# A change to a kernel

A Trainium2 kernel in raw Bass. Each change is traced through the code before it is run; then its result is given, and at the end why.

## The inputs

From the reference program:

~~~python
D_MODEL = 1024
BATCH = 1
SEQ = 512
DEPTH = 2
N_MIXERS = 2
S5_GROUP = 16
S5_GROUPS = D_MODEL // S5_GROUP
S5_STATE = 64
N_HEADS = 16
HEAD_DIM = D_MODEL // N_HEADS
IDX_HEADS = 8
IDX_DIM = 64
TOPK_MAX = 256
Q_BLOCK = 128
ROPE_THETA = 10000.0
D_FF = ((8 * D_MODEL // 3 + 255) // 256) * 256
N_S5 = (DEPTH + 1) // 2
N_DSA = DEPTH // 2
DSA_PROJ = 3 * D_MODEL + IDX_HEADS * IDX_DIM + IDX_DIM + IDX_HEADS
EPS = 1e-6
DEPTH_2 = 1
HEAD_DIM_2 = 64
MEM_LEN = 256
NORM_EPS = 1e-6
NEG = -1e30
SCALE = HEAD_DIM_2 ** -0.5
A_HEADS = 4
A_CONFIGS = ((128, 1), (512, 4), (2048, 16))
B_HEADS = 4
SB_BLOCK = 128
C_HEADS = 4
C_KV_HEADS = 2
C_WINDOW = 128
D_HEADS = 4
MOBA_BLOCK = 256
MOBA_TOPK = 3
MOBA_QCHUNK = 16
BAND_BLOCK = 128
REL_BUCKETS = 32
REL_MAX_DIST = 2048
A_BIAS_LO = 0
C_BIAS_LO = A_HEADS
D_BIAS_LO = A_HEADS + C_HEADS
REL_HEADS = A_HEADS + C_HEADS + D_HEADS
X_HEADS = 4
X_HEAD_DIM = 64
X_W = X_HEADS * X_HEAD_DIM
X_SCALE = X_HEAD_DIM ** -0.5
def setup_inputs(seed=0):
    out = dict(first_inputs(seed))
    for name, value in second_inputs(seed + 1).items():
        if name != "x":
            out[name + "_2"] = value
    return out
def setup_inputs(seed=0):
    import zlib
    import numpy as np
    out = dict(_drawn_inputs(seed))
    spreads = {}
    factors = {'s5_lambda_re': 8.0,
     'dsa_q_norm': 8.0,
     'dsa_k_norm': 8.0,
     'g_mix_2': 3.471,
     'g_group_2': 4.552,
     'sinks_2': 8.0,
     'g_cross_2': 8.0,
     'g_mem_2': 8.0,
     'g_mlp_2': 4.118,
     'g_final_2': 2.745}
    for name, (base, spread) in spreads.items():
        noise = np.random.default_rng([zlib.crc32(name.encode()), seed]).standard_normal(out[name].shape)
        drawn = base * np.exp(spread * noise) if base else spread * noise
        out[name] = jnp.asarray(drawn.astype(out[name].dtype))
    for name, factor in factors.items():
        out[name] = (out[name] * factor).astype(out[name].dtype)
    return out
~~~

## The kernel

This version passes the check below. Parts that the changes do not touch are left out, as marked.

~~~python
from contextlib import ExitStack
import numpy as np
import concourse.bass as bass
from concourse import mybir
F32 = mybir.dt.float32
F32R = mybir.dt.float32r
I32 = mybir.dt.int32
ALU = mybir.AluOpType
ACT = mybir.ActivationFunctionType
AX = mybir.AxisListType
P = 128
S = 512
D = 1024
TB = S // P
KT = D // P
# ... lines 16 to 20 left out
NC = S // CH
# ... lines 22 to 25 left out
HD = 64
NH = 16
NI = 8
TOPK = min(256, S // 4)
ROUNDS = TOPK // 8
DSA_W = 3 * D + NI * HD + HD + NI
# ... lines 32 to 39 left out
BIAS_W = S + P - 1
SLOT = 2048
GAINS = ["norm_mix0", "norm_mix1", "norm_ffn0", "norm_ffn1", "g_mix", "g_cross", "g_mem", "g_mlp", "g_group", "s5_d"]
def shape_constants():
# ... lines 44 to 47 left out
    ang = np.arange(S, dtype=f)[:, None] * inv[None, :]
# ... lines 49 to 81 left out
XO_SLOT = 112
# ... lines 83 to 85 left out
GLU_PANEL, FFN_PANEL, DSA_PANEL, WO_PANEL, VAB_PANEL = 0, [4, 16], 6, 14, 18
# ... lines 87 to 95 left out
def program(nc, w, out):
    with ExitStack() as ctx:
# ... lines 98 to 101 left out
        x_res = fixed("x_res", [P, TB, D])
        xT_hi = fixed("xT_hi", [P, KT, S], F32R)
        xT_lo = fixed("xT_lo", [P, KT, S], F32R)
        raw = fixed("raw", [P, 2, SLOT])
        w_hi = fixed("w_hi", [P, 2, SLOT], F32R)
        w_lo = fixed("w_lo", [P, 2, SLOT], F32R)
        arena = fixed("arena", [P, 2 * FT * S])
        spare = fixed("spare", [P, 3072])
        ident = fixed("ident", [P, P])
# ... lines 111 to 135 left out
        w_idx = fixed("w_idx", [P, TB, NI])
# ... lines 137 to 139 left out
        PS = ctx.enter_context(nc.psum_tensor("PS", [P, 8, 512], F32))
        KB = 1024
        region_at = {n: nc.lookup_mloc(t).addr for n, t in (
            ("arena", arena), ("spare", spare), ("x_hi", xT_hi), ("x_lo", xT_lo), ("w_hi", w_hi), ("w_lo", w_lo), ("raw", raw),
            ("x_res", x_res), ("rope", rope), ("rope_q", rope_q), ("rope_k", rope_k))}
        def place(name, where, at, shape, dt=F32):
            return nc.alloc_sbuf_tensor_at(name, shape, dt, offset=region_at[where] + at)
        u = place("u", "arena", 0, [NC, G, CH, GH])
        y = place("y", "arena", 0, [NC, NB, CH, P])
        xp = place("xp", "arena", 32 * KB, [NC, CH, D])
# ... lines 150 to 157 left out
        pw_r = place("pw_r", "spare", 0, [P, G, CH + 1])
        pw_i = place("pw_i", "spare", 2304, [P, G, CH + 1])
        pw_rs = place("pw_rs", "spare", 4608, [P, G, CH + 1])
        pw_is = place("pw_is", "spare", 6912, [P, G, CH + 1])
# ... lines 162 to 168 left out
        in_t = place("in_t", "w_hi", 0, [P, GB, 2, GP])
        taps = place("taps", "w_hi", 8 * KB, [P, GB, CH, GH])
        lag = place("lag", "w_hi", 12 * KB, [GH, GB, CH, GH])
        bar = place("bar", "w_lo", 0, [P, 2, G, GH])
        prod1 = place("prod1", "w_lo", 0, [P, G, NC // 4])
        prod2 = place("prod2", "w_lo", 4 * KB, [P, G, NC // 4])
        rot = place("rot", "rope_k", 0, [P, 3 * P + NC + GH])
        turns_i = place("turns_i", "w_lo", 0, [P, G // 2, NC], I32)
        turns = place("turns", "raw", 0, [P, G // 2, NC])
        v1 = place("v1", "w_lo", 0, [P, GB, NC])
        v2 = place("v2", "w_lo", 2 * KB, [P, GB, NC])
        glu_sg = place("glu_sg", "spare", 0, [P, 2, 256])
        glu_v = place("glu_v", "spare", 2 * KB, [P, 2, 256])
        z = place("z", "w_lo", 4 * KB, [P, GB, NC])
        cz = place("cz", "w_lo", 8 * KB, [P, GB, NC])
        sz = place("sz", "w_lo", 10 * KB, [P, GB, NC])
        states = place("states", "w_lo", 12 * KB, [P, GB, NC])
        skip = place("skip", "x_res", 0, [P, NB, GH])
        skip_v = place("skip_v", "x_res", 512, [P, NB])
        junk = place("junk", "arena", 16 * KB, [NC, D])
        g_row = place("g_row", "x_res", 8 * KB, [1, D])
        tmp_a = place("tmp_a", "x_res", 4 * KB, [P, GB, CH + 1, GH])
        taps_last = place("taps_last", "x_res", 4 * KB, [P, GB, CH, GH])
        FIRST_SLOTS = (GLU_SLOT + GLU_SLOTS, FFN_SLOT[0] + FT + 2 * len(FFN_DOWN), WO_SLOT + 4, HIN_SLOT)
        x_n = place("x_n", "arena", 0, [P, TB, D])
        x_out = place("x_out", "x_lo", 0, [P, TB, D])
        hT_hi = place("hT_hi", "arena", 0, [P, FT, S], F32R)
        hT_lo = place("hT_lo", "arena", FT * S * 4, [P, FT, S], F32R)
        gbuf = place("gbuf", "spare", 0, [P, 2, 2, 512])
        sq_junk = place("sq_junk", "spare", 8 * KB, [P, D])
        stage = place("stage", "arena", 0, [P, 2, TB, 512])
        qT = place("qT", "arena", 16 * KB, [P, KT, S])
        kT = place("kT", "arena", 32 * KB, [P, KT, S])
        v_dsa = place("v_dsa", "arena", 48 * KB, [P, TB, D])
        qiT = place("qiT", "arena", 64 * KB, [P, NI // 2, S])
        kiT = place("kiT", "arena", 72 * KB, [P, S])
# ... lines 205 to 210 stand in the diff
        BLK = [0, 0, 2 * P, 5 * P]
        score = place("score", "spare", 6 * KB, [P, 9 * P])
        ranked = place("ranked", "arena", 64 * KB, [P, 9 * P])
        chosen = place("chosen", "arena", 64 * KB + 36 * P, [P, 9 * P])
        equal = place("equal", "spare", 2 * KB, [P, 512])
        seen = place("seen", "spare", 4 * KB, [P, 512])
        probs = place("probs", "arena", 0, [P, 8, 512])
        probs_t = place("probs_t", "spare", 0, [P, 4, 512])
        taken = place("taken", "arena", 0, [P, 6, 512])
        stay = [place("stay0", "arena", 12 * KB, [P, 2, 512]), place("stay1", "spare", 8 * KB, [P, 2, 512])]
        o_stick = [place("o_stick0", "rope_k", 0, [P, S]), place("o_stick1", "arena", 86 * KB, [P, S])]
        squares = [place(f"squares{n}", where, at * KB, [P, S]) for n, (where, at) in enumerate((
            ("arena", 12), ("arena", 14), ("arena", 66), ("arena", 68), ("spare", 8), ("spare", 10), ("arena", 62), ("arena", 64)))]
        sum_rows = place("sum_rows", "spare", 0, [P, S])
        hqk = place("hqk", "arena", 16 * KB, [P, 16, S])
        v_ab = place("v_ab", "arena", 48 * KB, [P, TB, 512])
        v_cd = place("v_cd", "arena", 56 * KB, [P, TB, 384])
        bias = place("bias", "arena", 62 * KB, [P, NREL, S])
        basis = place("basis", "spare", 0, [BUCKETS + 3, BIAS_W])
        table = place("table", "spare", 3 * KB, [BUCKETS + 3, NREL])
        bias_v = place("bias_v", "spare", 4 * KB, [NREL, BIAS_W])
        bias_dram = nc.dram_tensor("bias_dram", (NREL, BIAS_W), F32, kind="Internal").ap()
        mem = place("mem", "w_hi", 0, [P, 2, D])
        mem_junk = place("mem_junk", "arena", 16 * KB, [P, D])
        mem_diag = place("mem_diag", "arena", 20 * KB, [P, 2, P])
        memT = place("memT", "w_lo", 8 * KB, [P, KT, MEM])
# ... lines 237 to 241 left out
        qxT = place("qxT", "arena", 66 * KB, [P, 2, S])
        g_last = place("g_last", "arena", 78 * KB, [P, D])
        w_raw = [sem("w_raw0"), sem("w_raw1")]
        w_rounded, w_split, w_used = sem("w_rounded"), sem("w_split"), sem("w_used")
        t_free, t_first = sem("t_free"), sem("t_first")
        n_free, n_ready = sem("n_free"), sem("n_ready")
# ... lines 248 to 338 left out
        HEAD_COLS = {"q0": 0, "q1": 512, "k0": D, "k1": D + 512, "v0": 2 * D, "v1": 2 * D + 512}
        def head_slot(name):
            return DSA_SLOT + 3 + 2 * HEADS.index(name)
        def head_panel(name):
            return DSA_PANEL + 2 + HEADS.index(name)
        def bank_freed(panel, tb):
            return TB + TB * panel + tb + 1
        @block.sync
        def _(sp):
# ... lines 348 to 365 left out
            def slot_free(g):
                sp.wait_ge(w_split, g - 1)
            def put(par, dst, src):
                sp.dma_start(dst, src).then_inc(w_raw[par], 16)
            def load_pair(par, a, b, n):
                v = raw[:, par, 0:KT * 2 * n].rearrange("p (k t n) -> p k t n", t=2, n=n)
                put(par, v[:, :, 0, :], a)
                put(par, v[:, :, 1, :], b)
            def load_rows(par, src, n):
                m = src.shape[1]
                v = raw[:, par, 0:m * n].rearrange("p (k n) -> p k n", n=n)
                put(par, v[:, 0:m // 2, :], src[:, 0:m // 2, :])
                put(par, v[:, m // 2:m, :], src[:, m // 2:m, :])
# ... lines 379 to 381 left out
            def glu_load(g, j, k):
                v = raw[:, g % 2, :].rearrange("p (k t n) -> p k t n", t=2, n=256)
                put(g % 2, v[:, :, 0, :], glu[:, k:k + 4, 256 * j:256 * j + 256])
                put(g % 2, v[:, :, 1, :], glu[:, k:k + 4, D + 256 * j:D + 256 * j + 256])
            for j in range(4):
                for k in range(0, KT, 4):
# ... lines 388 to 390 left out
                    if g == 0:
                        def table_copy(n):
                            side, gs = n // 2, slice(G // TABS * n, G // TABS * n + G // TABS)
                            of, to = slice(GP * side, GP * side + GP), slice(GP - GP * side, P - GP * side)
# ... lines 395 to 448 left out
            panel_loads(DSA_SLOT, w_in[:, :, 3 * D:3 * D + 512], 512)
            slot_free(DSA_SLOT + 2)
            load_rows((DSA_SLOT + 2) % 2, w_in[:, :, 3 * D + 512:DSA_W], DSA_W - 3 * D - 512)
# ... lines 452 to 503 left out
            load_rows(XO_SLOT % 2, tiles(w["w_xo_2"][0]), D)
            sp.dma_start(g_last[:, :], w["g_final_2"].rearrange("(a d) -> a d", a=1).broadcast_to([P, D])).then_inc(ld_last, 16)
# ... lines 506 to 525 left out
        def _(pool):
# ... lines 527 to 546 left out
            rsqrt(rstd[:, 32:34], ssq[:, 32:34], 2, 1.0 / D).then_inc(mem_rstd, 1)
            for half in range(2):
                rows = slice(CH // 2 * half, CH // 2 * half + CH // 2)
                pool.wait_ge(s5_sq, rows.stop)
                rsqrt(rstd[0:NC, rows], ssq[0:NC, rows], CH // 2, 1.0 / D, NC).then_inc(s5_rstd, 1)
            def split_rest(g, par):
                pool.wait_ge(w_rounded, g + 1)
                if isinstance(g, int) and g - 1 in FIRST_SLOTS:
                    pool.wait_ge(w_split, g)
                pool.tensor_tensor(w_lo[:, par, :], raw[:, par, :], f32(w_hi[:, par, :]), ALU.subtract).then_inc(w_split, 1)
# ... lines 557 to 583 left out
            def head_add(e):
                if e < TB:
                    pool.wait_ge(n_free, bank_freed(DSA_PANEL, e))
# ... lines 587 to 590 left out
            def key_rstd(n, panel, tb):
                if n < TB:
                    pool.wait_ge(n_free, bank_freed(panel, tb))
# ... lines 594 to 598 left out
            def query_rstd(tb):
                pool.wait_ge(n_free, bank_freed(head_panel("q1"), tb))
# ... lines 601 to 631 left out
            def invert_columns(units, u0):
                for e in range(len(units)):
                    c = slice(e % 8, e % 8 + 1)
# ... lines 635 to 664 left out
        def _(act):
            act.dma_start(ident[:, :], w["c_ident"]).then_inc(ld_const, 16)
# ... lines 667 to 688 left out
            act.activation(small[:, 1:3, :].rearrange("p a g -> p (a g)"), PS[:, 0, 0:2 * G], ACT.Copy).then_inc(s5_nat_sb, 1)
# ... lines 690 to 693 left out
            act.activation(b_n[:, :, :].rearrange("p g h -> p h g"),
                           PS[:, 1:3, :].rearrange("p b (h g) -> p (b h) g", g=G), ACT.Copy).then_inc(s5_nat_sb, 1)
            act.wait_ge(s5_nat, 3)
            act.activation(b_s[:, :, :].rearrange("p g h -> p h g"),
                           PS[:, 3:5, :].rearrange("p b (h g) -> p (b h) g", g=G), ACT.Copy).then_inc(s5_nat_sb, 1)
            act.wait_ge(gains_t, 1)
            act.activation(gains[:, :], PS[:, 0, 0:len(GAINS) * KT], ACT.Copy).then_inc(gains_sb, 1)
# ... lines 701 to 706 left out
            for m in range(2):
                act.activation(mem_diag[:, m, :], ident[:, :], ACT.Copy, scale=rstd[:, 32 + m:33 + m]).then_inc(mem_scale, 1)
            def mem_turned(i):
                act.wait_ge(mem_t, i + 1)
                for q in range(2):
                    k = 2 * i + q
                    ins = act.activation(memT[:, k, :], PS[:, 1 + i, MEM * q:MEM * q + MEM], ACT.Copy, scale=gains[:, 6 * KT + k:6 * KT + k + 1])
# ... lines 714 to 721 left out
            act.activation(b_s[:, 0:G // 2, :].rearrange("p g h -> p (g h)"), PS[:, 0, :], ACT.Copy)
            act.activation(b_s[:, G // 2:G, :].rearrange("p g h -> p (g h)"), PS[:, 7, :], ACT.Copy).then_inc(s5_bs, 1)
            square(4, 5)
            act.wait_ge(s5_nat, 4)
            act.activation(c_n[:, :, :].rearrange("p g h -> p (g h)"), PS[:, 5:7, :].rearrange("p b n -> p (b n)"), ACT.Copy).then_inc(s5_nat_sb, 1)
            act.wait_ge(s5_nat, 5)
            act.activation(c_s[:, :, :].rearrange("p g h -> p (g h)"), PS[:, 1:3, :].rearrange("p b n -> p (b n)"), ACT.Copy).then_inc(s5_nat_sb, 1)
            square(5, CH)
            def kv_copy(j):
                act.wait_ge(kv_done, j + 1)
                act.activation(kv_new[:, j, :], PS[:, 4 + 3 * j, :], ACT.Copy).then_inc(kv_sb, 1)
            act.wait_ge(s5_sq, CH)
            for s in range(CH):
# ... lines 735 to 737 left out
                act.activation(u[:, :, s, :], xp[:, s, :].rearrange("p (g h) -> p g h", h=GH), ACT.Copy,
# ... lines 739 to 743 left out
            def decay_out(b):
                if b >= 1:
                    act.wait_ge(s5_cz, b)
                act.activation(decay[:, :, 1:NC], r8[:, GB * b:GB * b + GB].unsqueeze(2).broadcast_to([P, GB, NC - 1]), ACT.Copy).then_inc(s5_dec, 1)
            def in_map_out(b):
# ... lines 749 to 751 left out
                act.activation(in_t[:, :, :, :], PS[:, 2:4, :].rearrange("p b (g r q) -> p (b g) r q", r=2, q=GP), ACT.Copy).then_inc(s5_int_sb, 1)
            def lag_out(b):
# ... lines 754 to 756 left out
                act.activation(lag[:, :, :, :].rearrange("p g t h -> p (g t h)"),
                               PS[0:GH, 0:2, :].rearrange("p b n -> p (b n)"), ACT.Copy).then_inc(s5_lag_sb, 1)
            def states_out(b):
# ... lines 760 to 762 left out
                act.activation(states[:, :, :].rearrange("p g c -> p (g c)"), PS[:, 5, :], ACT.Copy).then_inc(s5_x_sb, 1)
            def table(n):
                side, at = n // 2, G // TABS * (n % 2)
                rows, gs, of = slice(GP * side, GP * side + GP), slice(G // TABS * n, G // TABS * n + G // TABS), slice(at, at + G // TABS)
# ... lines 767 to 772 left out
            def round_slot(g, par, use):
                act.wait_ge(w_raw[par], use * 32)
                if not isinstance(g, int) or g >= 2:
                    act.wait_ge(w_used, g - 1)
                act.activation(w_hi[:, par, :], raw[:, par, :], ACT.Copy).then_inc(w_rounded, 1)
# ... lines 778 to 781 left out
            for q in range(8):
                act.wait_ge(s5_ut, q + 1)
                act.activation(uT[:, GB * q:GB * q + GB, :].rearrange("p g c -> p (g c)"), PS[:, TURN_BANKS[q], :], ACT.Copy).then_inc(s5_ut_sb, 1)
# ... lines 785 to 800 left out
            def turn_hi(j0, n, gain=None, width=S, dst=xT_hi, view=None, banks=4, k0=0, order=range(KT), at=0):
                for n_th in range(k0, n):
# ... lines 803 to 807 left out
                    act.activation(o, i, ACT.Copy, scale=1.0 if gain is None else gains[:, gain * KT + k:gain * KT + k + 1]).then_inc(x_hi_done, 1)
# ... lines 809 to 816 left out
            def norm_early(n, sem_x, value, cols=slice(0, 512)):
# ... lines 818 to 820 left out
            def square_row(n, tb, sem_x, value, cols=slice(512, D)):
                act.wait_ge(sem_x, value - (TB - 1 - tb))
                row_squares(2 * TB * n + TB + tb, tb, cols, tb)
            def right_row(n, tb):
                act.wait_ge(row_rstd, TB * n + tb + 1)
                act.activation(x_n[:, tb, 512:D], x_res[:, tb, 512:D], ACT.Copy, scale=rstd[:, tb:tb + 1]).then_inc(norm_right, 1)
            def norm_sq(n, sem_x, value, cols=slice(512, D)):
# ... lines 828 to 832 left out
            def half_hi(j0, gain, banks, i):
                act.wait_ge(turned, turns_until(j0) + i + 1)
                for q in range(2):
                    k, half = 2 * (i % 4) + q, slice(256 * (i // 4), 256 * (i // 4) + 256)
                    ins = act.activation(xT_hi[:, k, half], PS[:, banks[i], 256 * q:256 * q + 256], ACT.Copy,
# ... lines 838 to 858 left out
            def glu_gate(e):
                j, tb = divmod(e, TB)
                if tb < TB - 1:
                    act.wait_ge(n_ready, 3 * (GLU_PANEL + j) + tb + 1)
                else:
                    act.wait_ge(w_used, GLU_SLOT + 2 * j + 2)
                if e >= 2:
                    act.wait_ge(n_free, TB + e - 1)
# ... lines 867 to 872 left out
            norm_early(0, glu_done, 3 * TB, slice(0, 768))
            round_run(8, 1)
            last = (glu_done, 4 * TB, slice(768, D))
# ... lines 876 to 894 left out
            def ffn_act(layer):
# ... lines 896 to 906 left out
                norm_early(1 + 2 * layer, n_free, TB * (FFN_PANEL[layer] + 2))
                round_run(g0 + FT + 2 + m, m - 1)
                norm_halves(1 + 2 * layer, n_free, TB * (FFN_PANEL[layer] + 3), (2, 5)[layer] * KT, (1, 4)[layer],
                            (2 * PANEL_BANKS, FIRST_BANKS + LATE_BANKS)[layer], g0 + FT + 1 + 2 * m)
            ffn_act(0)
            def panel_wait(ni, tb, g_last_slot):
                if tb < TB - 1:
                    act.wait_ge(n_ready, 3 * ni + tb + 1)
                else:
                    act.wait_ge(w_used, g_last_slot + 1)
            def head_turned(pi, dst, at):
                for j in range(4):
                    act.wait_ge(head_t, 4 * pi + j + 1)
                    act.activation(dst[:, at + j, :], PS[:, j, :], ACT.Copy).then_inc(head_t_sb, 1)
            def head_square(name, tb):
                n = TB * ("q0", "q1", "k0", "k1").index(name) + tb
                if n >= 2:
                    prev = n - 2
                    act.wait_ge(n_free, bank_freed(head_panel(("q0", "q1", "k0", "k1")[prev // TB]), prev % TB))
                panel_wait(head_panel(name), tb, head_slot(name) + 1)
                act.activation(head_sq[:, n % 2, :], PS[:, 4 + tb, :], ACT.Square).then_inc(head_sq_done, 1)
            def key_scale(n):
                st = stage[:, (3 + n // TB) % 2, n % TB, :]
                if n < TB:
                    act.wait_ge(head_added, 3 * TB + n + 1)
                else:
                    act.wait_ge(n_free, bank_freed(head_panel("k1"), n - TB))
                act.wait_ge(head_rstd, n + 1)
                for h in range(8):
                    cols = slice(HD * h, HD * h + HD)
                    ins = act.activation(st[:, cols], st[:, cols], ACT.Copy, scale=head_rs[:, n % TB, h:h + 1])
                ins.then_inc(head_done, 1)
            def index_relu(e):
                n = P * (e // NI + 2)
                act.wait_ge(idx_dot, e + 1)
                act.activation(PS[:, e % 4, 0:n], PS[:, e % 4, 0:n], ACT.Relu, scale=HD ** -0.5).then_inc(idx_relu, 1)
# ... lines 943 to 949 stand in the diff
            g = head_slot("q0")
            head_turned(0, qiT, 0)
            act.wait_ge(ki_t, 1)
            act.activation(kiT[:, :], PS[:, 0, :], ACT.Copy).then_inc(ki_t_sb, 1)
            for i in range(4):
                index_relu(i)
            round_run(g + 2, 1)
            for tb in range(TB):
                head_square("q0", tb)
                index_relu(2 * tb + 4)
                index_relu(2 * tb + 5)
            round_run(g + 3, 1)
            g = head_slot("q1")
            for i in range(12, 3 * NI):
                index_relu(i)
            round_run(g + 2, 1)
            head_square("q1", 0)
            head_square("q1", 1)
            head_turned(1, qT, 0)
            head_square("q1", 2)
            head_square("q1", 3)
            round_run(g + 3, 1)
            def values_out(name, first, last):
                c = 512 * int(name[1])
                for tb in range(first, last):
                    panel_wait(head_panel(name), tb, head_slot(name) + 1)
                    act.activation(v_dsa[:, tb, c:c + 512], PS[:, 4 + tb, :], ACT.Copy).then_inc(n_free, 1)
# ... lines 977 to 1003 left out
            def exponent(units, u0, t, ring):
                cols, c, sink = units[t][1].shape[1], slice(t % 8, t % 8 + 1), units[t][6]
# ... lines 1006 to 1013 left out
            def columns_act(units, u0, columns, ring=8, gained=False, ahead=0):
                n = len(units) // 2
                def turned_copy(p):
# ... lines 1017 to 1020 left out
                    act.activation(probs_t[:, s:s + 2, 0:cols], PS[:, 4:6, 0:cols], ACT.Copy).then_inc(col_turn_sb, 1)
                def columns_hi(g):
                    o, i = columns(xT_hi, g)
                    act.wait_ge(col_pv, u0 // 2 + 4 * g + 4)
                    if gained:
                        act.activation(squares[SOFT_TILES[g]][:, :], i, ACT.Square).then_inc(soft_sq, 1)
                        act.activation(o, i, ACT.Copy, scale=group_gain(SOFT_TILES[g])).then_inc(x_hi_done, 1)
                    else:
                        act.activation(o, i, ACT.Copy).then_inc(x_hi_done, 1)
# ... lines 1030 to 1048 left out
            norm_early(2, n_free, TB * (WO_PANEL + 2))
            round_run(WO_SLOT + 4, 1)
            norm_halves(2, n_free, TB * (WO_PANEL + 3), 4 * KT, 3, FIRST_BANKS + LATE_BANKS, WO_SLOT + 5)
            ffn_act(1)
            def tiles_out(g, ti, dst, scale=1.0, width=S, pair=None, between=None):
                pair = ti % 2 if pair is None else pair
                act.wait_ge(t_first, ti + 1)
                act.activation(dst[:, 0, :], PS[:, 2 * pair, 0:width], ACT.Copy, scale=scale).then_inc(xq_sb, 1)
                if between is not None:
                    between()
                act.wait_ge(w_used, g + 1)
                act.activation(dst[:, 1, :], PS[:, 2 * pair + 1, 0:width], ACT.Copy, scale=scale).then_inc(t_free, 1)
            def tile_out(name, t):
# ... lines 1062 to 1064 left out
                else:
                    act.wait_ge(w_used, g + 1)
                ins = act.activation(hqk[:, at + t, :], PS[:, 2 * (ti % 2) + t, :], ACT.Copy, scale=HD ** -0.5 if name[1] == "q" else 1.0)
                if t == 1:
                    ins.then_inc(t_free, 1)
            def panel_out(panel, g, dst, n):
                for tb in range(TB):
                    panel_wait(panel, tb, g)
                    act.activation(dst[:, tb, :], PS[:, 4 + tb, 0:n], ACT.Copy).then_inc(n_free, 1)
# ... lines 1074 to 1083 left out
            def stick_copy(t):
# ... lines 1085 to 1088 left out
                act.activation(probs_t[:, t % 4, 0:cols], PS[:, 6, 0:cols], ACT.Copy).then_inc(st_turn_sb, 1)
            def stick_out(i):
                act.wait_ge(st_pv, 4 * i + 4)
                act.activation(o_stick[i][:, :], PS[:, 7, :], ACT.Copy).then_inc(st_out, 1)
# ... lines 1093 to 1104 left out
            act.activation(bias_v[:, 0:512], PS[0:NREL, 4, :], ACT.Copy)
            act.activation(bias_v[:, 512:BIAS_W], PS[0:NREL, 5, 0:BIAS_W - 512], ACT.Copy).then_inc(bias_row_sb, 1)
# ... lines 1107 to 1118 left out
            act.dma_start(bias[:, :, :], bass.AP(tensor=bias_dram.tensor, offset=0, ap=[[1, P], [BIAS_W, NREL], [1, S]]))\
# ... lines 1120 to 1138 left out
            act.activation(sum_rows[:, :], PS[:, 5, :], ACT.Copy).then_inc(grp_row, 1)
            act.wait_ge(grp_sum, 2)
            act.activation(ssq[:, 16:32], PS[:, 5, :].rearrange("p (a b) -> p a b", b=32)[:, :, 0], ACT.Copy).then_inc(grp_sq, 1)
            round_run(HOUT_SLOT + 2, 2)
            norm_early(4, n_free, TB * (HOUT_PANEL + 2))
            round_run(HOUT_SLOT + 4, 1)
            norm_sq(4, n_free, TB * (HOUT_PANEL + 3))
# ... lines 1146 to 1153 left out
            norm_early(5, n_free, TB * (XO_PANEL + 2))
            norm_sq(5, n_free, TB * (XO_PANEL + 3))
            turn_hi(X_MLP, KT, gain=7, banks=8)
            round_run(XO_SLOT + 2, 1)
            for part in range(MLP_PARTS):
                g0, t0, h0 = MLP_SLOT[part], MLP_TILE[part], MLP_HID[part]
                with act.Fori(0, MT // 4) as i:
                    for j in range(2):
# ... lines 1162 to 1165 left out
                        act.wait_ge(w_used, i * 2 + (g0 + j + 1))
# ... lines 1167 to 1170 left out
                if part:
                    norm_early(6, n_free, TB * (MLP_PANEL[1] + 2))
                round_run(g0 + MT // 2 + 2 + MT // 4, MT // 4)
            norm_sq(6, n_free, TB * (MLP_PANEL[1] + 3))
        @block.vector
        def _(dve):
# ... lines 1177 to 1186 left out
            dve.memset(neg_max[:, 1:2], 0.0).then_inc(n_free, TB)
# ... lines 1188 to 1264 left out
            for side in range(2):
                rows, gs = slice(GP * side, GP * side + GP), slice(G // 2 * side, G // 2 * side + G // 2)
# ... lines 1267 to 1276 left out
            def output_map(b):
                o = out_a[b % 3]
                gs = slice(GB * b, GB * b + GB)
# ... lines 1280 to 1286 left out
            def input_map(b):
                gs = slice(GB * b, GB * b + GB)
# ... lines 1289 to 1295 left out
            def rotate_in(b):
                gs = slice(GB * b, GB * b + GB)
# ... lines 1298 to 1368 left out
            def norm_halves(n, add, j0, gain, banks):
                g = FIRST_SLOTS[n]
                dve.wait_ge(w_rounded, g + 1)
                dve.wait_ge(w_split, g)
                tt(w_lo[:, g % 2, :], raw[:, g % 2, :], f32(w_hi[:, g % 2, :]), ALU.subtract).then_inc(w_split, 1)
# ... lines 1374 to 1389 left out
            def glu_add(e):
                j, tb = divmod(e, TB)
                dve.wait_ge(glu_sig, e + 1)
                tt(glu_v[:, e % 2, :], PS[:, 4 + tb, 0:256], glu_sg[:, e % 2, :], ALU.mult).then_inc(n_free, 1)
                dve.wait_ge(n_free, TB + e + 1)
# ... lines 1395 to 1399 left out
            def add_row(ni, g_done, cols, tb, extra=0):
                if tb < TB - 1:
                    dve.wait_ge(n_ready, ni * 3 + (tb + 1 + extra))
                else:
                    dve.wait_ge(w_used, g_done)
                tt(x_res[:, tb, cols], x_res[:, tb, cols], PS[:, 4 + tb, :], ALU.add).then_inc(n_free, 1)
# ... lines 1406 to 1410 left out
            def ffn_dve(layer):
                t0, h0 = FFN_TILE[layer], FFN_HID[layer]
                g0 = FFN_SLOT[layer]
                with dve.Fori(0, FT // 2) as i:
                    for j in range(2):
                        pair = (t0 + j) % 2
                        dve.wait_ge(w_used, i * 2 + (g0 + j + 1))
# ... lines 1418 to 1442 left out
            def last_keys(tb):
# ... lines 1444 to 1455 left out
                tt(stage[:, 0, tb, :], ps, head_s[:, tb, :], ALU.add).then_inc(n_free, 1)
            def scale_keys(tb):
                st = stage[:, 0, tb, :].rearrange("p (h d) -> p h d", d=HD)
                dve.wait_ge(head_rstd, TB + tb + 1)
                dve.wait_ge(n_free, bank_freed(head_panel("k1"), tb))
# ... lines 1461 to 1472 left out
            def head(name, tb):
# ... lines 1474 to 1480 left out
                dve.tensor_reduce(sums, head_sq[:, n % 2, :].rearrange("p (h d) -> p h d", d=HD), AX.X, ALU.add).then_inc(n_free, 1)
            for tb in range(TB):
                if tb < TB - 1:
                    dve.wait_ge(n_ready, 3 * DSA_PANEL + tb + 1)
                else:
                    dve.wait_ge(w_used, DSA_SLOT + 2)
                head_turn(tb, rope, tb).then_inc(n_free, 1)
# ... lines 1488 to 1581 left out
            dve.wait_ge(idx_sum, 3 * NI)
# ... lines 1583 to 1621 left out
            def stick_rows(p):
# ... lines 1623 to 1626 left out
                if i == 0:
                    dve.wait_ge(st_out, 2)
                    dve.wait_ge(w_used, VCD_SLOT + 2)
                tt(squares[k][:, :], o, o, ALU.mult).then_inc(stick_sq, 1)
                link(ts(xT_hi[:, k, :], o, group_gain(k), None, ALU.mult))
                stt(xT_lo[:, k, :], o, group_gain(k), f32(xT_hi[:, k, :]), ALU.mult, ALU.subtract).then_inc(stick_x, 1)
# ... lines 1633 to 1635 left out
            for c, (j, s, tb, i) in enumerate(HOUT_STEPS):
                slot = 2 * j + s
                if tb == TB - 1 and i == 1:
                    dve.wait_ge(w_used, HOUT_SLOT + slot + 1)
# ... lines 1640 to 1645 left out
                if hout_last((j, s, tb, i)):
                    ins.then_inc(n_free, 1)
# ... lines 1648 to 1653 left out
            for j in range(2):
                for tb in range(TB):
                    if j == 1 and tb == TB - 1:
                        dve.wait_ge(w_used, XO_SLOT + 1)
                    else:
                        dve.wait_ge(n_ready, 3 * XO_PANEL - 6 + TB * j + tb + 1)
                    xs = x_res[:, tb, 512 * j:512 * j + 512]
                    tt(xs, xs, PS[:, 4 + tb, :], ALU.add).then_inc(n_free, 1)
# ... lines 1662 to 1664 left out
            for part in range(MLP_PARTS):
# ... lines 1666 to 1678 left out
                for i in range(2):
                    add_panel(i + MLP_PANEL[part], i * m + (g0 + MT // 2 + m), slice(512 * i, 512 * i + 512), -5,
                              norm=6 if part and i else None)
        @block.tensor
        def _(pe):
            mm, tr = pe.matmul, pe.transpose
            id64 = ident[0:64, 0:64]
            pe.wait_ge(ld_const, 16 * 2)
            pe.wait_ge(ld_lam, 16 * 4)
            for j in range(2):
                ins = tr(PS[:, 0, G * j:G * j + G], nat_l[:, j, :, :].rearrange("g a p -> g (a p)"), id64)
            ins.then_inc(s5_nat, 1)
            pe.wait_ge(ld_b, 16 * 3)
            for order, bank in ((0, 1), (1, 3)):
                for h in range(GH):
                    ins = tr(PS[:, bank + h // 8, G * (h % 8):G * (h % 8) + G],
# ... lines 1695 to 1698 left out
            tr(PS[:, 0, 0:len(GAINS) * KT], gain_rows[:, :], ident[0:len(GAINS) * KT, 0:len(GAINS) * KT]).then_inc(gains_t, 1)
# ... lines 1700 to 1719 left out
            for b in range(NB):
                ins = tr(PS[:, 5 + b // 4, P * (b % 4):P * (b % 4) + P], nat_c[:, b, 0:2, :].rearrange("g a p -> g (a p)"), ident[:, :])
            ins.then_inc(s5_nat, 1)
            pe.wait_ge(mem_t_sb, 2)
            for b in range(NB):
                ins = tr(PS[:, 1 + b // 4, P * (b % 4):P * (b % 4) + P], nat_c[:, b, 1:3, :].rearrange("g a p -> g (a p)"), ident[:, :])
# ... lines 1726 to 1750 left out
            def s5_in_turn(b):
# ... lines 1752 to 1754 left out
                for g in range(GB):
                    ins = tr(PS[:, 2 + g // 4, P * (g % 4):P * (g % 4) + P], in_w[:, g, :, :].rearrange("p s h -> p (s h)"), ident[:, :])
                ins.then_inc(s5_int, 1)
            def s5_lags(b):
# ... lines 1759 to 1765 left out
                for half in range(2):
                    o = PS[0:GH, half, :].rearrange("p (g n) -> p g n", n=P)[:, :, 0:GH]
                    ins = mm(o, skip[:, b, :], ident[:, 64 * half:64 * half + 64].rearrange("p (g h) -> p g h", h=GH), start=False, stop=True)
# ... lines 1769 to 1776 left out
            def s5_rotate_in(b):
# ... lines 1778 to 1781 left out
                mm(PS[:, bank, :], ident[:, :], v1[:, :, :].rearrange("p g c -> p (g c)"), start=True, stop=False)
                mm(PS[:, bank, :], rot[:, 0:P], v2[:, :, :].rearrange("p g c -> p (g c)"), start=False, stop=True).then_inc(s5_w, 1)
            def s5_rotate_out(b):
# ... lines 1785 to 1787 left out
                mm(PS[:, 5, :], ident[:, :], cz[:, :, :].rearrange("p g c -> p (g c)"), start=True, stop=False)
# ... lines 1789 to 1795 left out
            for q in range(8):
# ... lines 1797 to 1802 left out
                for g in range(GB):
                    ins = tr(PS[:, TURN_BANKS[q], NC * g:NC * g + NC], u[:, GB * q + g, :, :].rearrange("p t h -> p (t h)"), id64)
# ... lines 1805 to 1809 left out
            def s5_turn(first, last):
                for b in range(first, last):
# ... lines 1812 to 1814 left out
                    for s in range(CH):
                        ins = tr(PS[:, b % 4, NC * s:NC * s + NC], y[:, b, s, :], id64)
# ... lines 1817 to 1832 left out
            def three(o, wgt_hi, wgt_lo, x_hi, x_lo, weights_stay, first, last):
                for n, (a, c) in enumerate(((wgt_hi, x_hi), (wgt_lo, x_hi), (wgt_hi, x_lo))):
                    ins = mm(o, a if weights_stay else c, c if weights_stay else a,
                             start=first and n == 0, stop=last and n == 2)
                return ins
            def n_slot(g, par, ni, ks, hi, lo, first, last, n=512, tbs=TB, inc=1, turns=None, after=None):
                pe.wait_ge(w_split, g + 1)
                for tb in range(tbs):
                    if turns is not None:
                        pe.wait_ge(x_lo_done, turns[tb])
                    if first:
                        pe.wait_ge(n_free, ni * TB + (tb + 1))
                    for j, k in enumerate(ks):
                        cols = slice(n * j, n * j + n)
                        ins = three(PS[:, 4 + tb, 0:n], w_hi[:, par, cols], w_lo[:, par, cols],
                                    hi[:, k, P * tb:P * tb + P], lo[:, k, P * tb:P * tb + P], False,
                                    first and j == 0, last and j == len(ks) - 1)
                    if tb == tbs - 1:
                        ins.then_inc(w_used, 1)
                    elif last:
                        ins.then_inc(n_ready, inc)
                    if after is not None:
                        after(tbs * last + tb)
            def t_slot(g, par, ti, pair, hi, lo, width=S, step=(2 * P, P), turns=None, after=None):
                pe.wait_ge(w_split, g + 1)
                pe.wait_ge(t_free, ti + 1)
                def tile(t, k):
                    at = step[0] * k + step[1] * t
                    cols = slice(at, at + P)
                    ins = three(PS[:, 2 * pair + t, 0:width], w_hi[:, par, cols], w_lo[:, par, cols],
                                hi[:, k, 0:width], lo[:, k, 0:width], True, k == 0, k == KT - 1)
                    if k == KT - 1:
                        ins.then_inc(w_used if t else t_first, 1)
# ... lines 1866 to 1887 left out
            def half_turn(n, tb, banks, j0, freed=None):
                pe.wait_ge(norm_left, TB * n + tb + 1)
                pe.wait_ge(norm_right, TB * n + tb + 1)
                if freed is not None and tb == 2:
                    pe.wait_ge(n_free, freed)
                for i in range(4):
                    if tb == 2 and banks[4 + i] in banks[0:4]:
                        pe.wait_ge(x_lo_done, j0 + banks.index(banks[4 + i]) + 1)
                    for q in range(2):
                        k, at = 2 * i + q, 256 * q + P * (tb % 2)
                        ins = tr(PS[:, banks[4 * (tb // 2) + i], at:at + P], x_n[:, tb, P * k:P * k + P], ident[:, :])
                    if tb % 2:
                        ins.then_inc(turned, 1)
            def n_slot_halves(g, par, ni, ks, hi, lo, n, banks, j0):
                pe.wait_ge(w_split, g + 1)
                for tb in range(TB):
                    for j, k in enumerate(ks):
                        if tb == TB - 1 and j == 2:
                            half_turn(n, 1, banks, j0)
                        cols = slice(512 * j, 512 * j + 512)
                        ins = three(PS[:, 4 + tb, :], w_hi[:, par, cols], w_lo[:, par, cols],
                                    hi[:, k, P * tb:P * tb + P], lo[:, k, P * tb:P * tb + P], False, False, j == len(ks) - 1)
                    ins.then_inc(w_used if tb == TB - 1 else n_ready, 1)
                    if tb == 2:
                        half_turn(n, 0, banks, j0)
            def t_slot_halves(g, par, ti, n, j0, freed):
                banks = FIRST_BANKS + LATE_BANKS
                pe.wait_ge(w_split, g + 1)
                pe.wait_ge(t_free, ti + 1)
                def tile(t, k, half):
                    cols, width = slice(256 * k + P * t, 256 * k + P * t + P), slice(256 * half, 256 * half + 256)
                    return three(PS[:, t, width], w_hi[:, par, cols], w_lo[:, par, cols],
                                 xT_hi[:, k, width], xT_lo[:, k, width], True, k == 0, k == KT - 1)
# ... lines 1921 to 1936 left out
                ins.then_inc(w_used, 1)
            def n_slot_first(g, par, ni, n, j0):
                banks = 2 * PANEL_BANKS
                pe.wait_ge(w_split, g + 1)
                def rows(i, tb):
                    pe.wait_ge(x_lo_done, j0 + 4 * (tb // 2) + i + 1)
                    if i == 0:
                        pe.wait_ge(n_free, ni * TB + tb + 1)
                    for k in (2 * i, 2 * i + 1):
                        cols = slice(512 * k, 512 * k + 512)
                        ins = three(PS[:, 4 + tb, :], w_hi[:, par, cols], w_lo[:, par, cols],
                                    xT_hi[:, k, P * tb:P * tb + P], xT_lo[:, k, P * tb:P * tb + P], False, k == 0, False)
# ... lines 1949 to 1958 left out
                rows(1, 3).then_inc(w_used, 1)
            for j in range(4):
                for k in range(2 if j < 3 else 1):
                    g = GLU_SLOT + 2 * j + k
                    n_slot(g, g % 2, GLU_PANEL + j, range(4 * k, 4 * k + 4), xT_hi, xT_lo, k == 0, k == 1,
                           turns=None if j else [4 * k + 4] * TB)
            g = GLU_SLOT + 7
            n_slot_halves(g, g % 2, GLU_PANEL + 3, range(4, KT), xT_hi, xT_lo, 0, FIRST_BANKS + LATE_BANKS, KT)
            def turn_normed(n, upper_first=False):
                def turn(k, tb):
                    ins = tr(PS[:, k, P * tb:P * tb + P], x_n[:, tb, P * k:P * k + P], ident[:, :])
# ... lines 1970 to 1990 left out
            def ffn_pe(layer, n, j0, freed):
                g0, t0, h0 = FFN_SLOT[layer], FFN_TILE[layer], FFN_HID[layer]
                t_slot_halves(g0, g0 % 2, t0, n, j0, freed)
                t_slot(g0 + 1, (g0 + 1) % 2, t0 + 1, 1, xT_hi, xT_lo)
                with pe.Fori(0, FT // 2 - 1) as i:
                    for j in range(2):
                        t_slot(i * 2 + (g0 + j + 2), (g0 + j) % 2, i * 2 + (t0 + j + 2), (t0 + j) % 2, xT_hi, xT_lo)
                g0 += FT
                m = len(FFN_DOWN)
                for i in range(2):
                    k = 0
                    for j, rows in enumerate(FFN_DOWN):
# ... lines 2003 to 2006 left out
                                          (2 * PANEL_BANKS, FIRST_BANKS + LATE_BANKS)[layer], (2, 5)[layer] * KT)
                        else:
                            n_slot(g, g % 2, ni, range(k, k + rows), hT_hi, hT_lo, j == 0, j == m - 1)
                        k += rows
            ffn_pe(0, 0, KT, TB * (GLU_PANEL + 5))
            def panel(g0, ni, n=512, after=None):
                for k in range(2):
                    n_slot(g0 + k, (g0 + k) % 2, ni, range(4 * k, 4 * k + 4), xT_hi, xT_lo, k == 0, k == 1, n, after=after)
            def turn_heads(pi):
                if pi < 3:
                    pe.wait_ge(head_added, TB * (pi + 1))
                else:
                    pe.wait_ge(head_done, TB * (pi - 2) - (2 if pi == 4 else 0))
                if pi == 4:
                    pe.wait_ge(key_scaled, 2)
                if pi in (2, 3):
                    pe.wait_ge(idx_chosen, pi - 1)
                for j in range(4):
                    if pi >= 1:
                        pe.wait_ge(head_t_sb, 4 * (pi - 1) + j + 1)
                    for tb in range(TB):
                        ins = tr(PS[:, j, P * tb:P * tb + P], stage[:, pi % 2, tb, P * j:P * j + P], ident[:, :])
                    ins.then_inc(head_t, 1)
# ... lines 2030 to 2036 stand in the diff
                        pe.wait_ge(head_t_sb, 4)
                        pe.wait_ge(ki_t_sb, 1)
                    if i >= 2:
                        pe.wait_ge(idx_sum, 2 * i - 2)
                    for e in (2 * i, 2 * i + 1):
                        b, h = e // NI + 1, e % NI
                        half = slice(HD * (h % 2), HD * (h % 2) + HD)
                        mm(PS[:, e % 4, 0:P * (b + 1)], qiT[half, h // 2, P * b:P * b + P], kiT[half, 0:P * (b + 1)],
# ... lines 2045 to 2050 stand in the diff
                    pe.wait_ge(head_t_sb, 1)
                    for tb in range(TB):
                        ins = tr(PS[:, 0, P * tb:P * tb + P], ki_st[:, tb, :, :].rearrange("p a d -> p (a d)"), ident[:, :])
                    ins.then_inc(ki_t, 1)
                if place == 3:
                    index_dots((0, 1))
                if place >= 4:
                    index_dots((place - 2,))
            def index_rest(place):
                if place < 4:
                    index_dots(((6,), (7, 8), (9, 10), (11,))[place])
                if place == 5:
                    pe.wait_ge(idx_sum, 3 * NI)
                    turn_heads(1)
            panel(head_slot("q0"), head_panel("q0"), after=index_first)
            panel(head_slot("q1"), head_panel("q1"), after=index_rest)
            panel(head_slot("v0"), head_panel("v0"))
            turn_heads(2)
            panel(head_slot("k0"), head_panel("k0"))
            panel(head_slot("k1"), head_panel("k1"))
            turn_heads(3)
            def columns_dot(units, u0, s_read, t):
                q, k, half = units[t][0], units[t][1], HD * (t % 2)
# ... lines 2074 to 2076 left out
            def columns_pe(units, u0, j0, s_read, banks=None, ring=8, ahead=0):
                n = len(units) // 2
                def turn(e):
                    pe.wait_ge(col_norm, u0 + e + 1)
                    for j in range(len(units[e][3])):
                        ins = tr(PS[:, 4 + e % 2, P * j:P * j + P], probs[:, e % ring, P * j:P * j + P], ident[:, :])
# ... lines 2083 to 2093 left out
                for p in range(n + 3):
# ... lines 2095 to 2097 left out
                    if p == 2 and banks is not None:
                        pe.wait_ge(n_free, banks)
# ... lines 2100 to 2114 left out
            columns_pe(dsa_units, DSA_UNIT, 3 * KT, col_max, TB * (DSA_PANEL + 9), ahead=2)
            g, last = WO_SLOT, 3 * KT + KT
            n_slot(g, g % 2, WO_PANEL, range(4), xT_hi, xT_lo, True, False, turns=[last - 4, last - 4, last - 1, last])
            n_slot(g + 1, (g + 1) % 2, WO_PANEL, range(4, KT), xT_hi, xT_lo, False, True, turns=[last] * TB)
            g = WO_SLOT + 2
            n_slot(g, g % 2, WO_PANEL + 1, range(4), xT_hi, xT_lo, True, False)
            n_slot_halves(g + 1, (g + 1) % 2, WO_PANEL + 1, range(4, KT), xT_hi, xT_lo, 2, FIRST_BANKS + LATE_BANKS, 4 * KT)
            ffn_pe(1, 2, 4 * KT, TB * (WO_PANEL + 3))
            def hin_tile(name, turns=None, after=None):
                g, ti, _, _ = HIN_TILES[name]
                t_slot(g, g % 2, ti, ti % 2, xT_hi, xT_lo, step=(192, 64) if name == "ck" else (256, P), turns=turns, after=after)
            def stick_dots(p):
                if p == 0:
                    pe.wait_ge(n_free, TB * (VAB_PANEL + 2))
# ... lines 2129 to 2133 left out
            def stick_turn(t):
# ... lines 2135 to 2137 left out
                for j in range(len(stick_units[t][3])):
                    ins = tr(PS[:, 6, P * j:P * j + P], taken[:, t % 6, P * j:P * j + P], ident[:, :])
# ... lines 2140 to 2189 left out
            def turn_sums():
                pe.wait_ge(grp_row, 1)
                for tb in range(TB):
                    ins = tr(PS[:, 5, P * tb:P * tb + P], sum_rows[:, P * tb:P * tb + P], ident[:, :])
                ins.then_inc(grp_sum, 1)
            for c, (j, s, tb, i) in enumerate(HOUT_STEPS):
                g, bank = HOUT_SLOT + 2 * j + s, HOUT_BANKS[c % 8]
                par = g % 2
                if tb == 0 and i == 0:
                    pe.wait_ge(w_split, g + 1)
# ... lines 2200 to 2207 left out
                if c >= 8:
                    past = HOUT_STEPS[c - 8]
                    if hout_last(past):
                        pe.wait_ge(n_free, bank_freed(HOUT_PANEL + past[0], past[2]))
                    else:
                        pe.wait_ge(ho_free, hout_freed(c - 8))
                for hp in range(2):
                    k, cols = 2 * HOUT_GROUPS[s][i] + hp, slice(512 * (2 * i + hp), 512 * (2 * i + hp) + 512)
                    ins = three(PS[:, bank, :], w_hi[:, par, cols], w_lo[:, par, cols], xT_hi[:, k, P * tb:P * tb + P],
                                xT_lo[:, k, P * tb:P * tb + P], False, hp == 0, hp == 1)
                ins.then_inc(w_used if tb == TB - 1 and i == 1 else ho_ready, 1)
# ... lines 2219 to 2229 left out
            t_slot(XQ_SLOT, XQ_SLOT % 2, XQ_TILE, 0, xT_hi, xT_lo, turns=X_XQ + KT, after=mem_ahead)
            pe.wait_ge(t_free, XQ_TILE + 3)
            columns_pe(mem_units, MEM_UNIT, X_MEM, col_prob, ahead=1)
            par = XO_SLOT % 2
            pe.wait_ge(w_split, XO_SLOT + 1)
            def xo_part(j, tb, k):
                if k == 0:
                    pe.wait_ge(n_free, TB * (XO_PANEL + j) + tb + 1)
                pe.wait_ge(x_lo_done, X_MEM + 1 + (k if tb < 3 else 1))
                cols = slice(D * k + 512 * j, D * k + 512 * j + 512)
                ins = three(PS[:, 4 + tb, :], w_hi[:, par, cols], w_lo[:, par, cols],
                            xT_hi[:, k, P * tb:P * tb + P], xT_lo[:, k, P * tb:P * tb + P], False, k == 0, k == 1)
                if k == 1:
                    ins.then_inc(w_used if j == 1 and tb == TB - 1 else n_ready, 1)
# ... lines 2244 to 2250 left out
            for part in range(MLP_PARTS):
                g0, t0, h0 = MLP_SLOT[part], MLP_TILE[part], MLP_HID[part]
                with pe.Fori(0, MT // 4) as i:
                    for j in range(2):
                        t_slot(i * 2 + (g0 + j), (g0 + j) % 2, i * 2 + (t0 + j), j, xT_hi, xT_lo,
# ... lines 2256 to 2258 left out
                with pe.Fori(0, 2) as i:
                    for j in range(m):
                        pe.wait_ge(hid_done, h0 + 2 * j + 4)
                        n_slot(i * m + (g0 + j), (g0 + j) % 2, i + MLP_PANEL[part], range(4 * j, 4 * j + 4), hT_hi, hT_lo,
# ... lines 2263 to 2269 left out
def kernel(**inputs):
# ... lines 2271 to 2280 left out
    out = nc.dram_tensor("out_x", (S, D), F32, kind="ExternalOutput").ap()
# ... lines 2282 to 2284 left out
~~~

## The check

Each version is built for the chip and then run in the instruction-level simulator with its race detector on. The run must end, and the outputs must be finite and agree with the reference within bounds. A version can fail by a data race, a semaphore race, a deadlock, NaN or inf, wrong values, a read of memory that it has not written, or a refusal by the build. The simulator fills memory that was never written with NaN and refuses most reads of bytes that still belong to an earlier tile.

## Change 1, to the kernel above

~~~diff
--- before.py
+++ after.py
@@ -205,6 +205,7 @@
         head_s = place("head_s", "arena", 74 * KB, [P, TB, 512])
         head_sq = place("head_sq", "arena", 82 * KB, [P, 2, 512])
         ki_raw = place("ki_raw", "spare", 0, [P, TB, HD + NI])
+        ki_wide = place("ki_wide", "spare", 4 * KB, [HD + NI, S])
         ki_n = place("ki_n", "spare", 8 * KB, [P, TB, HD])
         ki_c = place("ki_c", "spare", 1152, [P, TB, HD])
         ki_st = place("ki_st", "spare", 9 * KB, [P, TB, 2, HD])
@@ -943,7 +944,9 @@
             g = DSA_SLOT
             round_run(g + 2, 2)
             act.wait_ge(w_used, g + 3)
-            act.activation(ki_raw[:, :, :], PS[:, 4:8, 0:HD + NI], ACT.Copy).then_inc(n_free, TB)
+            act.activation(ki_wide[:, :], PS[0:HD + NI, 4, :], ACT.Copy).then_inc(n_free, TB - 1)
+            act.wait_ge(n_ready, 3 * (DSA_PANEL + 1) + 3)
+            act.activation(ki_raw[:, :, :], PS[:, 7, 0:TB * (HD + NI)].rearrange("p (t n) -> p t n", n=HD + NI), ACT.Copy).then_inc(n_free, 1)
             act.wait_ge(n_free, bank_freed(DSA_PANEL + 1, TB - 1))
             act.activation(ki_c[:, :, :], ki_raw[:, :, 0:HD], ACT.Square).then_inc(ki_squared, 1)
             round_run(g + 4, 1)
@@ -2030,7 +2033,21 @@
             g = DSA_SLOT
             n_slot_first(g, g % 2, DSA_PANEL, 1, 2 * KT)
             n_slot(g + 1, (g + 1) % 2, DSA_PANEL, range(4, KT), xT_hi, xT_lo, False, True, turns=[3 * KT] * TB)
-            n_slot(g + 2, (g + 2) % 2, DSA_PANEL + 1, range(KT), xT_hi, xT_lo, True, True, DSA_W - 3 * D - 512)
+            def key_columns(g):
+                par, n = g % 2, HD + NI
+                pe.wait_ge(w_split, g + 1)
+                pe.wait_ge(n_free, bank_freed(DSA_PANEL, 0))
+                for k in range(KT):
+                    cols = slice(n * k, n * k + n)
+                    ins = three(PS[0:n, 4, :], w_hi[:, par, cols], w_lo[:, par, cols], xT_hi[:, k, :], xT_lo[:, k, :], True, k == 0, k == KT - 1)
+                ins.then_inc(w_used, 1)
+            def key_rows():
+                n = HD + NI
+                pe.wait_ge(n_free, bank_freed(DSA_PANEL + 1, TB - 2))
+                for tb in range(TB):
+                    ins = tr(PS[:, 7, n * tb:n * tb + n], ki_wide[:, P * tb:P * tb + P], ident[0:n, 0:n])
+                ins.then_inc(n_ready, TB - 1)
+            key_columns(g + 2)
             def index_dots(dots):
                 for i in dots:
                     if i == 0:
@@ -2045,6 +2062,7 @@
                            start=True, stop=True).then_inc(idx_dot, 1)
             def index_first(place):
                 if place == 0:
+                    key_rows()
                     turn_heads(0)
                 if place == 2:
                     pe.wait_ge(ki_done, 2)
~~~

### Trace

1. Hunks in order.
 - `ki_wide`: new fp32 tile at `spare` +4 KB, [72, 512], 2 KB per partition.
 - ACT: the single copy of banks 4 to 7 with `n_free` +4 becomes a copy of PS[0:72, 4, :] into `ki_wide` with +3, a wait on `n_ready`, then a copy of bank 7 into `ki_raw` with +1.
 - PE: `n_slot(g + 2 ...)` for panel 7 becomes `key_columns(g + 2)` on bank 4, and `key_rows` is added on bank 7 with `n_ready` +3.
 - `index_first(0)` now calls `key_rows()` before `turn_heads(0)`.

2. Shapes and operand legality. In `three(PS[0:n, 4, :], w_hi[:, par, cols], ..., True, ...)` the weights stay. The stationary operand is [128, 72], the moving one is `xT_hi[:, k, :]` [128, 512], and the output is [72, 512] fp32, exactly one 2 KB bank. Columns `n*k` for k = 0, 3, 7 start at 0, 216 and 504, and the last ends at 576, which matches the `(k n)` layout of `load_rows`. The start flag is set only for k = 0, n = 0, and stop only for k = 7, n = 2. The product is the transpose of the old one, with the same three terms. The shape is legal.

3. `key_rows`: the input `ki_wide[:, 128tb : 128tb+128]` is [72, 128], the identity is [72, 72], and the output is [128, 72] at columns 0, 72, 144 and 216, ending at 288. ACT reads `PS[:, 7, 0:288]` as [128, 4, 72] into `ki_raw[:, :, :]` of the same shape. Transposes do not accumulate across these column ranges, so clearing the bank's bits is harmless. Values and token order agree with what `ki_raw` held before.

4. Does `ki_wide` overlap something alive? It covers `spare` 4096 to 6144. `ki_raw` ends at 1152, `ki_c` at 2176, `ki_n` begins at 8 KB, `ki_st` at 9 KB and `score` at 6 KB. `seen` shares 4 KB, but it belongs to the selection after the index dots, which PE issues after `key_rows`. `gbuf` ends at 8 KB and is used in the FFN, whose output feeds these projections. No clash shows among the printed placements. ACT writes all 72 rows and 512 columns before PE reads them.

5. Counts of `n_free`. DVE's initial increment gives 4. `bank_freed(panel, tb)` = 4 + 4·panel + tb + 1. After panels 0 to 5 the value is 28. Panel 6 adds four from DVE, `head_turn(tb, rope, tb).then_inc(n_free, 1)`, to 32. Panel 7 adds 3 and then 1 from ACT, to 36. The totals are unchanged.

6. Can the new PE waits hang? `key_columns` waits for 29, which is DVE's tb 0. ACT waits for `w_used` g+3, then gives +3. PE's slot g+3 tb 0 waits for 8·4+1 = 33. DVE alone cannot exceed 32, so 33 includes ACT's +3, and bank 4 is free. `key_rows` waits for `bank_freed(7, 2)` = 35 = 28+4+3, so it needs all of DVE's increments and ACT's. Bank 7 has then been read by DVE's tb 3, and `ki_wide` is complete.
 PE gives `n_ready` +3. ACT's wait is 3·7+3 = 24, the old total after panel 7. ACT then frees bank 7, reaching 36, and PE's q0 tb 3 waits for 36. Slot g+3 was already rounded by `round_run(g + 2, 2)`. No cycle appears in the printed lines.

7. Banks 5 and 6: the q0 panel's tb 1 and tb 2 follow `key_rows`, so they run after 35, hence after DVE read these banks. Bank 7 passes PE, ACT, PE through 24 and 36. The bank handoffs are closed.

8. Is ACT's +3 ordered behind DVE's second to fourth increments? In the old `n_slot(g + 2)`, the row waits were `ni * TB + (tb + 1)` = 29, 30, 31, 32, and `w_used` g+3 came from tb 3, after 32. ACT's increment therefore could not happen before all four DVE increments.
 Now PE waits only for `bank_freed(DSA_PANEL, 0)` = 29 before `w_used` g+3. DVE's tb 3 itself begins only at `w_used` g+2, which is when PE may enter `key_columns`. ACT's printed waits just ahead of the +3 are the rounding waits on `w_raw` and on `w_used`, the latter up to g+2, and `act.wait_ge(w_used, g + 3)`. None names DVE's later increments.

9. Does any wait lie in the mixed range? Pool has `head_add(e)`: `if e < TB: pool.wait_ge(n_free, bank_freed(DSA_PANEL, e))`, which is 29, 30, 31, 32 for e = 0 to 3. Take DVE after its tb 0 (29) and ACT adding 3: the value is 32. Pool's waits for 30, 31 and 32 all pass, though DVE has not finished `head_turn` for tb 1 to 3. Pool would then take rows that DVE has not finished. With DVE at 31, ACT's +3 gives 34 and the wait for 32 passes as well. Each of these waits can be met by either DVE's or ACT's increment.

10. Could another edge restore the order? `key_columns` also waits for `w_split` g+3, which is Pool's or DVE's split of slot g+2. If Pool split that slot only after its `head_add` calls, the order would return. The Pool call order is left out. Slot g+2 may be rounded at `w_used` g+1, before panel 6's end, so an early split is allowed. Issue order among engines gives nothing: the architecture page of the Trainium skill says engines run in parallel and synchronize only through semaphores. The 24 matmuls of 512 columns give DVE some time, so actual values may come out right, but time is no ordering edge.

11. Does the later wait for 35 cure it? It stands on PE only and protects bank 7 and `ki_wide`. It is not ahead of Pool's 30 to 32, nor ahead of ACT's +3, which it depends on.

12. Weighing: arithmetic, space, banks and totals hold. The relaxed wait of 29 before `w_used` g+3 leaves ACT's +3 to `n_free` concurrent with DVE's increments to 30, 31 and 32, while Pool waits on exactly those values. The expected first failure is a semaphore race on `n_free`. Wrong rows or a data race in the head data would be its consequence. The doubt left is the unseen Pool order, which could close the edge.

Verdict before the run: it fails with a semaphore race (chance of passing: 30 in 100).

### Result

The version failed with a semaphore race.

~~~text
SemaphoreRace: Activation (I-2158) increments semaphore 107:n_free from 32 to 35 and is not ordered after Pool (I-1001)'s wait for it >= 30, which can be met by DVE (I-4204) (incremented it to 30) and also by this update: on hardware the wait may pass after either.
~~~

## Trying a fix

Steps 8 and 9 found this fault. Activation's `ki_wide` copy takes `n_free` from 32 to 35; Pool's wait for 30 belongs to `head_add(1)`, which DVE's increment to 30 should meet. A wait for 32 on Activation orders its update behind all four counted DVE increments.

~~~diff
--- before.py
+++ after.py
@@ -945,4 +945,5 @@
             round_run(g + 2, 2)
             act.wait_ge(w_used, g + 3)
+            act.wait_ge(n_free, bank_freed(DSA_PANEL, TB - 1))
             act.activation(ki_wide[:, :], PS[0:HD + NI, 4, :], ACT.Copy).then_inc(n_free, TB - 1)
             act.wait_ge(n_ready, 3 * (DSA_PANEL + 1) + 3)
~~~

DVE alone brings `n_free` to 32, so Activation's +3 now follows every increment that Pool's waits for 29 to 32 count. The totals stay 35 and 36, and DVE's four rows need nothing from the new copy, so the wait adds no printed cycle. `key_columns` may still start at 29. The remaining risk is the left-out order on Pool and DVE: a split of slot g+3 placed behind the key work would deadlock with `key_rows`. Chance of passing: 82 in 100.

The patched version passed the check.

The run confirms that Activation's wait for 32 closes the reported race and that the split order which the forecast left open, a guess at left-out lines, does not deadlock here; the patched version was not run on a chip. The patch cures the fault and keeps the early start of `key_columns` at 29. It gives up the overlap of the `ki_wide` copy with DVE's later `head_turn` rows.

## Why change 1 failed

The rule is that an increment which a `wait_ge` did not count, but which can also meet it, must be ordered after that wait, or after the increments that it counted. Before the change the removed `n_slot` gave the second order: its row waits ended at 32 before its last row raised `w_used`, on which ACT waited. A chip could be harmed too (not run): the architecture page of the Trainium skill says engines run in parallel and synchronize only through semaphores, so Pool may start on a row DVE has not finished. `head_add`'s body is left out, so the exact data is likely only.

The trace in hindsight. The forecast before the first run was right. Steps 8 and 9 decided it, and both hold. The recount agrees: 28 after panel 5, 32 after panel 6, 35 and 36 in panel 7, and 24 for `n_ready`. The early values of step 9, 32 from DVE at 29 and 34 from DVE at 31, are possible schedules; the message shows another. Step 10 rested on the left-out Pool call order, and the result settles it: no hidden edge puts ACT's update behind Pool's wait or behind the increment that it counted. The patched version, which differs by one added wait, supports the closings of steps 2 to 7 in the simulator only.

To carry over. When a rewritten block waits for fewer values of a counter shared by several engines, check which later increments those removed waits kept in order, and whether another engine waits on a value in between.
